# Two-layer block: windowed attention, SwiGLU, state-space mixer, mixture of experts

A Trainium2 kernel in raw Bass, and a series of changes to it. Each change is traced through the code, then its result is given.

The sync engine streams weight tiles through the `RAW`-slot ring `raw`; for all but some of the `ada_w` tiles, the scalar engine rounds the tile into `w_hi`, the vector engine puts the remainder into `w_lo`, and the tensor engine multiplies both parts into three `acc` pairs in PSUM. Transposes and small products are numbered as pieces. Piece c uses `xb[c % 2]`: the tensor engine raises `xb_full` when it is filled, and the engine that empties it raises `xb_done[c % 2]`, which `open_piece` waits for before it fills that bank again. For the attention stage a table of relative biases goes through DRAM into `bias_rev`, and `bias_turn` multiplies it by `reversal` so that `bias_in` can copy it into `bias` for `unit_scores`. SBUF buffers sit at fixed offsets and share bytes across stages, `bias_rev` with `a_hi` and `a_lo` among them, so semaphore counts and each engine's own program order keep their uses apart.

## The inputs

The reference program's inputs, by name, type and shape:

~~~text
x: float32 [1, 256, 1024]
c: float32 [1, 1024]
ada_w: float32 [2, 1024, 6144]
ada_b: float32 [2, 6144]
norm_gain: float32 [2, 2, 1024]
rel_bias: float32 [32, 16]
attn_w_qkv: float32 [1, 1024, 1536]
attn_q_gain: float32 [1, 64]
attn_k_gain: float32 [1, 64]
attn_sinks: float32 [1, 16]
attn_w_o: float32 [1, 1024, 1024]
ssm_w_in: float32 [1, 1024, 5152]
ssm_conv_w: float32 [1, 4, 3072]
ssm_conv_b: float32 [1, 3072]
ssm_dt_bias: float32 [1, 32]
ssm_a_log: float32 [1, 32]
ssm_d: float32 [1, 32]
ssm_norm_w: float32 [1, 2048]
ssm_w_out: float32 [1, 2048, 1024]
ffn_w_gu: float32 [1, 1024, 7168]
ffn_w_down: float32 [1, 3584, 1024]
moe_w_router: float32 [1, 1024, 8]
moe_w_gu: float32 [1, 8, 1024, 7168]
moe_w_down: float32 [1, 8, 3584, 1024]
~~~

## The kernel

This version passes the check below. Parts that the changes do not touch are left out, as marked.

~~~python
import math
import numpy as np
import concourse.bass as bass
from concourse import mybir
P = 128
D = 1024
SEQ = 256
T = SEQ // P
KD = D // P
HEADS, KV, HD = 16, 4, 64
GQ = HEADS // KV
QKV = (HEADS + 2 * KV) * HD
WINDOW, BUCKETS, MAXDIST = 128, 32, 128
DI = 2 * D
SH, SHD, SG, NS = 32, 64, 4, 128
HG = SH // SG
XBC = DI + 2 * SG * NS
NPROJ = DI + XBC + SH
TAPS = 4
CH = XBC // P
FF = 7 * D // 2
EXPERTS = 8
EPS = 1e-6
MASKED = -1e30
HALF = 512
TW = 1024
RAW = 12
SPLIT = 4
FJ = FF // HALF
FK = FF // P
BODY = FJ * KD + FK
LEAD = 3
assert BODY % RAW == 0 and BODY % SPLIT == 0
IS_SCALE = (0, 1, 0, 0, 1, 0)
MOD_SLOT = ((0, 1, 2, 3, 4, 5), (0, 1, 2, 3, 4, 6))
def bucket_of(dist):
    exact = BUCKETS // 2
    if dist < exact:
        return dist
    return min(BUCKETS - 1, exact + int(math.log(dist / exact) / math.log(MAXDIST / exact) * (BUCKETS - exact)))
# ... lines 41 to 54 left out
def build(nc, A, out, square_in, table_in, overflow_at=P, debug=None):
    f32, f32r, i32, u32 = mybir.dt.float32, mybir.dt.float32r, mybir.dt.int32, mybir.dt.uint32
    ACT = mybir.ActivationFunctionType
    ALU = mybir.AluOpType
    AX = mybir.AxisListType
    top = [(nc.sbuf_base + 31) // 32 * 32]
    def place(name, shape, dtype=f32, at=None):
        size = int(np.prod(shape[1:])) * 4
        if at is None:
            at = top[0]
            top[0] += (size + 31) // 32 * 32
        return nc.alloc_sbuf_tensor_at(name, shape, dtype, offset=at)
    def area(size):
        top[0] += size
        return top[0] - size
# ... lines 70 to 73 left out
    A_AT = area(2 * KD * SEQ * 4)
    U_AT = area(2 * FK * SEQ * 4)
    mod = place("mod", [P, 7, D])
    S_AT = area(2 * D * 4)
    square = place("square", [P, 5, P])
    F_AT = area(4096)
# ... lines 80 to 90 left out
    ident, ones, tri, tri_strict, column = (square[:, n, :] for n in range(5))
    rel_rows = place("rel_rows", [BUCKETS, HEADS], f32, A_AT + 512)
    vec_rows = place("vec_rows", [P, P], f32, A_AT)
    a_hi = place("a_hi", [P, KD, SEQ], f32r, A_AT)
    a_lo = place("a_lo", [P, KD, SEQ], f32r, A_AT + KD * SEQ * 4)
    ada = place("ada", [P, 2, D], f32, S_AT)
    hm = place("hm", [P, T, D], f32, S_AT)
    h_hi = place("h_hi", [P, FK, SEQ], f32r, U_AT)
    h_lo = place("h_lo", [P, FK, SEQ], f32r, U_AT + FK * SEQ * 4)
    h = place("h", [P, T, HALF], f32, F_AT)
    qkv = place("qkv", [P, T, QKV], f32, U_AT)
    bias = place("bias", [P, HEADS, 2 * P], f32, U_AT + 12288)
    bias_rev = place("bias_rev", [P, KV, GQ, 2 * P], f32, A_AT)
    BIAS_PLACE = (0, 2, 1, 3)
    reversal = mod[:, 6, 0:P]
    q_t = place("q_t", [P, KD, SEQ], f32, U_AT + 28672)
    k_t = place("k_t", [P, KV, SEQ], f32, U_AT + 36864)
    sc = place("sc", [P, 2, GQ * 2 * P], f32, U_AT + 40960)
    qk_square = place("qk_square", [P, (HEADS + KV) * HD], f32, U_AT + 40960)
    p_t = [place("p_t0", [P, 1, GQ * P], f32, U_AT + 53248), place("p_t1", [P, 2, GQ * P], f32, U_AT + 49152)]
    k2 = place("k2", [P, T, KV, 2, HD], f32, U_AT + 53248)
    sinks = place("sinks", [P, HEADS], f32, F_AT)
    qk_gain = place("qk_gain", [P, 2, HD], f32, F_AT + 64)
    relb = place("relb", [BUCKETS + 1, HEADS], f32, F_AT + 576)
    table = place("table", [BUCKETS + 1, 3 * P], f32, F_AT + 640)
    reltab = place("reltab", [HEADS, 3 * P], f32, F_AT + 2176)
    NQK = HEADS + KV
    qk_ss = place("qk_ss", [P, NQK], f32, F_AT + 3712)
    stat = place("stat", [P, 2, 4, GQ], f32, F_AT + 3808)
    z_s = place("z_s", [P, T, DI], f32, U_AT)
    xbc = place("xbc", [P, T, XBC], f32, U_AT + 16384)
# ... lines 122 to 143 left out
    EH = FK * P * 4
# ... lines 145 to 163 left out
    acc = [nc.alloc_psum_tensor(f"acc{n}", [P, 2 * HALF], f32) for n in range(3)]
    xb = [nc.alloc_psum_tensor(f"xb{n}", [P, HALF], f32) for n in range(2)]
    rel_dram = nc.dram_tensor("rel_scratch", (HEADS, 3 * P), f32, kind="Internal").ap()
    def r32(ap):
        return ap.bitcast(f32)
# ... lines 169 to 197 left out
                         "yroot", "yn_ready"))
    t_hi_ready, t_lo_ready, tw_in, tw_exp, mask_ready, route_ready = (
        sem(n) for n in ("t_hi_ready", "t_lo_ready", "tw_in", "tw_exp", "mask_ready", "route_ready"))
    pick_ready, put_ready, yd_hi_ready, yd_lo_ready, final_step = (
        sem(n) for n in ("pick_ready", "put_ready", "yd_hi_ready", "yd_lo_ready", "final_step"))
    def ada_after(s):
        return (s + 1) * 6 * KD // BODY != s * 6 * KD // BODY
    n_ada = 6 * KD
    raw0, spl0, pc0, pr0 = {}, {}, {}, {}
    at = [0, 0, 0, 0]
    for stage, raws, splits, pieces, pairs in (
        ("start", 0, 0, 2, 0), ("ada", 2 * KD, 2 * KD, 0, 2), ("norm0", 0, 0, 4, 0),
        ("qkv", 12, 12, 0, 4), ("heads", 0, 0, 6 + 2, 0), ("attend", 4 * KD, 0, 20 + 6, 12),
        ("wo", KD, KD, 0, 2), ("norm1", 0, 0, 4, 0),
        ("ffn", BODY + n_ada, BODY, 2 * FJ + 16, 2 * FJ + 2), ("norm2", 0, 0, 4, 0),
        ("proj", 5 * KD, 5 * KD, 1, 10), ("conv", 0, 0, 22, 0), ("sums", 0, 0, 1, 0),
        ("ssd", 0, 0, 8, 16), ("ynorm", 0, 0, 8, 0), ("wout", 2 * KD, 2 * KD, 0, 2),
        ("norm3", 0, 0, 4, 0), ("route", 0, 0, 2, 0), ("moe", 0, 0, 0, 0),
    ):
        raw0[stage], spl0[stage], pc0[stage], pr0[stage] = at
        at = [a + b for a, b in zip(at, (raws, splits, pieces, pairs))]
    def body_pieces(mixture):
        after = {}
        for j in range(FJ):
            after.setdefault(KD * (j + 1) + 3, []).extend(("h", j, t) for t in range(1 if mixture else T))
# ... lines 223 to 241 left out
    PIECES = {False: body_pieces(False), True: body_pieces(True)}
    assert sum(len(v) for v in PIECES[True].values()) == 16
    assert sum(len(v) for v in PIECES[False].values()) == 2 * FJ + 16
    def pieces_read_after(mixture, s):
        last = s == BODY - 1
        found = list(PIECES[mixture].get(s - LEAD, []))
        if last:
            for later in range(s - LEAD + 1, BODY):
                found += PIECES[mixture].get(later, [])
        return found
    UNITS = [(g, b) for g in range(KV) for b in range(T)]
    PER_UNIT = 4 * KD // len(UNITS)
    def score_pair(u):
        return pr0["attend"] + 3 * (u // 2) + u % 2
    def ada_pair(c):
        return pr0["ada"] + c if c < 2 else pr0["attend"] + 3 * (c - 2) + 2
    att_piece, out_piece, bias_piece, n = {}, {}, {0: pc0["heads"] + 3}, pc0["attend"]
    for u, (g, b) in enumerate(UNITS):
        if u:
            out_piece[u - 1] = n
            n += 1
        att_piece[u] = n
        n += b + 1
        if u < KV - 1:
            bias_piece[u + 1] = n
            n += 2
    out_piece[len(UNITS) - 1] = n
    assert n + 1 == pc0["wo"]
    def turn_piece(t, part):
        return pc0["heads"] + 5 * t + part
    SUNITS = [(c, g) for c in range(T) for g in range(SG)]
    ssd_pair, n = {}, pr0["ssd"]
    for what in [("a", 0), ("a", 1)] + [w for u in range(8) for w in ([("y", u)] + ([("a", u + 2)] if u < 6 else []))]:
        ssd_pair[what] = n
        n += 1
    def full_no(n):
        return len(UNITS) + n - pr0["ssd"] + 1
    NCV = CH // 2
    CBACK = 10
    cv_piece, n = {}, pc0["conv"]
    for what in [("f", 0), ("f", 1)] + [w for q in range(NCV) for w in (([("b", q)] if q < CBACK else []) + ([("f", q + 2)] if q < NCV - 2 else []))]:
        cv_piece[what] = n
# ... lines 284 to 287 left out
    ROUND_PIECES = 4 + 16 * EXPERTS + 4
# ... lines 289 to 300 left out
        def raw_no(self, s):
            extra = 0 if self.mixture else s * n_ada // BODY
            return self.raw + s + extra
# ... lines 304 to 310 left out
        def full(self, j):
            return self.spl + KD * (j + 1) + self.e * BODY
    def rep(e, per):
        return e * per
    def swiglu_source(w_gu, w_down, s):
        if s < FJ * KD:
            j, k = divmod(s, KD)
            return w_gu[k * P:(k + 1) * P, :].rearrange("p (h n) -> p h n", h=2)[:, :, j * HALF:(j + 1) * HALF]
        k = s - FJ * KD
        return w_down[k * P:(k + 1) * P, :]
    block = nc.Block()
    with block:
        @block.sync
        def _(sp):
# ... lines 325 to 331 left out
            def row(src, n):
                return bass.AP(src.tensor, src.offset, [[0, P], [1, n]])
            sp.dma_start(square[:, :, :], square_in[:, 0:5 * P].rearrange("p (n m) -> p n m", n=5)).then_inc(ld_square, 16)
            sp.dma_start(reversal, square_in[:, 5 * P:6 * P]).then_inc(ld_square, 16)
            sp.dma_start(vec_rows[0:KD, :], A["c"].rearrange("b (k p) -> (b k) p", p=P)).then_inc(ld_vecs, 16)
            sp.dma_start(vec_rows[KD:KD + TAPS * CH, :], A["ssm_conv_w"][0].rearrange("t (k p) -> (t k) p", p=P)).then_inc(ld_vecs, 16)
# ... lines 338 to 343 left out
            sp.dma_start(w_r[:, :, :], A["moe_w_router"][0].rearrange("(k p) n -> p k n", p=P)).then_inc(ld_router, 16)
            sp.dma_start(sinks[:, :], row(A["attn_sinks"], HEADS)).then_inc(ld_att, 16)
            sp.dma_start(qk_gain[:, 0, :], row(A["attn_q_gain"], HD)).then_inc(ld_att, 16)
            sp.dma_start(qk_gain[:, 1, :], row(A["attn_k_gain"], HD)).then_inc(ld_att, 16)
            def ada_load(layer, no, i):
                c, k = divmod(i, KD)
                load(no, A["ada_w"][layer, k * P:(k + 1) * P, c * D:(c + 1) * D])
            no = 0
            for i in range(2 * KD):
                ada_load(0, no, i)
                no += 1
                if i == KD:
                    for half in range(2):
                        sp.dma_start(mod[:, 1 + 3 * half, :], row(A["norm_gain"][0, half:half + 1, :], D)).then_inc(ld_gain, 16)
                    sp.wait_ge(xb_done[1], 1)
                    sp.dma_start(rel_dram, reltab[:, :]).then_inc(st_rel, 16)
            w = A["attn_w_qkv"][0]
            for k in range(KD):
                load(no, w[k * P:(k + 1) * P, 0:D])
                no += 1
            for k in range(0, KD, 2):
                load(no, w[k * P:(k + 2) * P, D:QKV].rearrange("(h p) n -> p h n", h=2))
                no += 1
            for i in range(2 * KD, 6 * KD):
                if i == 2 * KD + RAW:
                    sp.wait_ge(st_rel, 16)
                    sp.wait_ge(w_used, spl0["heads"])
                    for g in range(KV):
                        sp.dma_start(bias_rev[:, BIAS_PLACE[g], :, :],
                                     bass.AP(rel_dram.tensor, g * GQ * 3 * P, [[1, P], [3 * P, GQ], [1, 2 * P]])).then_inc(ld_bias, 16)
                ada_load(0, no, i)
                no += 1
            for k in range(KD):
                load(no, A["attn_w_o"][0, k * P:(k + 1) * P, :])
                no += 1
            if debug == "x0":
                sp.wait_ge(x_ready, 1)
                sp.dma_start(out[0].rearrange("(t p) n -> p t n", p=P), x[:, :, :]).then_inc(st_out, 16)
                sp.wait_ge(st_out, 16)
                return
            n = 0
            for s in range(BODY):
# ... lines 386 to 407 left out
            sp.wait_ge(norm_free, 1)
            sp.dma_start(mod[:, 0:2, :], bass.AP(A["ssm_norm_w"].tensor, 0, [[0, P], [1, DI]])).then_inc(ld_norm, 16)
            for k in range(2 * KD):
                load(no, A["ssm_w_out"][0, k * P:(k + 1) * P, :])
# ... lines 412 to 418 left out
            def experts(rnd):
                with sp.Fori(0, EXPERTS) as e:
                    for s in range(BODY):
                        load(raw0["moe"] + rnd * EXPERTS * BODY + s,
                             swiglu_source(A["moe_w_gu"][0, e], A["moe_w_down"][0, e], s), e)
# ... lines 424 to 432 left out
        def _(act):
            steps = [0]
            def own(ins):
                steps[0] += 1
                ins.then_inc(act_step, 1)
                act.wait_ge(act_step, steps[0])
            def split_hi(no, w, e=0, per=0, per_raw=0):
                act.wait_ge(raw_ready[no % RAW], 16 * (no // RAW + 1) + rep(e, 16 * per_raw // RAW))
                if w >= SPLIT:
                    act.wait_ge(w_used, w - SPLIT + 1 + rep(e, per))
                act.activation(w_hi[:, w % SPLIT, :], raw[:, no % RAW, :], ACT.Copy).then_inc(hi_ready, 1)
            def piece(c):
                act.wait_ge(xb_full, c + 1)
                return xb[c % 2]
            def gemm(stage, evacuate, groups):
                i = 0
                pr = pr0[stage]
                def out_of(gi):
                    act.wait_ge(w_used, spl0[stage] + sum(groups[:gi + 1]))
                    evacuate(gi, pr + T * gi)
                for gi, n_tiles in enumerate(groups):
                    for k in range(n_tiles):
                        split_hi(raw0[stage] + i, spl0[stage] + i)
                        i += 1
                        if evacuate and gi and k == 1:
                            out_of(gi - 1)
                if evacuate:
                    out_of(len(groups) - 1)
            def norm(n, stage):
                if n == 0:
                    act.wait_ge(ld_x, 16)
                else:
                    act.wait_ge(x_ready, n)
                for t in range(T):
                    act.activation(hm[:, t, :], x[:, t, :], ACT.Square, accum_out=ss[:, t:t + 1]).then_inc(ss_ready, 1)
                act.wait_ge(ms_ready, n + 1)
                act.activation(rs[:, :], ms[:, :], ACT.Sqrt).then_inc(root_ready, 1)
                if n == 3:
                    for t in range(T):
                        act.wait_ge(hm_ready, T * n + t + 1)
                        act.activation(t_hi[:, t, :], hm[:, t, :], ACT.Copy).then_inc(t_hi_ready, 1)
                for t in range(T):
                    for hf in range(2):
                        b = piece(pc0[stage] + 2 * t + hf)
                        act.activation(a_hi[:, 4 * hf:4 * hf + 4, t * P:(t + 1) * P],
                                       b[:, :].rearrange("p (k m) -> p k m", k=4), ACT.Copy).then_inc(xb_hi, 1)
            b = piece(0)
            act.activation(vecs[:, :], b[:, 0:P], ACT.Copy).then_inc(xb_done[0], 1)
            act.wait_ge(xb_done[0], 1)
            act.activation(cond[:, :], vecs[:, 0:KD], ACT.Silu).then_inc(cond_ready, 1)
            act.wait_ge(cond_ready, 1)
            act.activation(cond_hi[:, :], cond[:, :], ACT.Copy).then_inc(cond_ready, 1)
            b = piece(1)
            act.activation(reltab[:, :], b[0:HEADS, 0:3 * P], ACT.Copy).then_inc(xb_done[1], 1)
            def ada_hi(first, n):
                for i in range(first, first + n):
                    split_hi(raw0["ada"] + i, spl0["ada"] + i)
            ada_hi(0, 2 * KD)
            norm(0, "norm0")
            def qkv_out(g, pr):
                lo, n = (0, D) if g == 0 else (D, QKV - D)
                for t in range(T):
                    act.activation(qkv[:, t, lo:lo + n], acc[(pr + t) % 3][:, 0:n], ACT.Copy).then_inc(acc_done[(pr + t) % 3], 1)
            gemm("qkv", qkv_out, (KD, KD // 2))
            pr = pr0["qkv"]
            for q in range(3):
                act.wait_ge(acc_done[q], len([m for m in range(pr + 4) if m % 3 == q]))
            act.sem_inc(qkv_ready, 1)
            for t in range(T):
                if t:
                    act.wait_ge(qk_ms, t)
                act.activation(qk_square[:, :], qkv[:, t, 0:NQK * HD], ACT.Square).then_inc(qk_sq, 1)
                act.wait_ge(qk_ms, t + 1)
                act.activation(qk_ss[:, :], qk_ss[:, :], ACT.Sqrt).then_inc(qk_root, 1)
            def bias_in(g):
                for m in range(2):
                    n, c = 2 * g + m, bias_piece[g] + m
                    b = piece(c)
                    act.activation(bias[:, 2 * n:2 * n + 2, :], b[:, :].rearrange("p (k m) -> p k m", k=2), ACT.Copy).then_inc(xb_done[c % 2], 1)
            for t in range(T):
                for part in range(3):
                    c = turn_piece(t, part)
                    b = piece(c)
                    dst = k_t[:, :, t * P:(t + 1) * P] if part == 2 else q_t[:, 4 * part:4 * part + 4, t * P:(t + 1) * P]
                    act.activation(dst, b[:, :].rearrange("p (k m) -> p k m", k=4), ACT.Copy).then_inc(xb_done[c % 2], 1)
                if t == 0:
                    bias_in(0)
            def exps(u):
                g, blk = UNITS[u]
                w = P * (blk + 1)
                act.wait_ge(max_ready, u + 1)
                for i in range(GQ):
                    act.activation(sc[:, u % 2, i * w:(i + 1) * w], sc[:, u % 2, i * w:(i + 1) * w], ACT.Exp,
                                   bias=stat[:, u % 2, 1, i:i + 1], accum_out=stat[:, u % 2, 2, i:i + 1])
                act.activation(stat[:, u % 2, 3, :], stat[:, u % 2, 3, :], ACT.Exp).then_inc(exp_ready, 1)
            def probs_out(u):
                g, blk = UNITS[u]
                for kc in range(blk + 1):
                    c = att_piece[u] + kc
                    b = piece(c)
                    act.activation(p_t[blk][:, kc, :], b[:, :], ACT.Copy).then_inc(xb_done[c % 2], 1)
            def heads_hi(u):
                g, blk = UNITS[u]
                b = piece(out_piece[u])
                act.activation(a_hi[:, 2 * g:2 * g + 2, blk * P:(blk + 1) * P],
                               b[:, 0:2 * P].rearrange("p (k m) -> p k m", k=2), ACT.Copy).then_inc(xb_hi, 1)
            exps(0)
            for u in range(8):
                if u:
                    heads_hi(u - 1)
                if u < 7:
                    exps(u + 1)
                probs_out(u)
                if u < KV - 1:
                    bias_in(u + 1)
            heads_hi(7)
            gemm("wo", None, (KD,))
            if debug == "x0":
                return
            norm(1, "norm1")
            def body(B):
                e = B.e
                for s in range(BODY):
                    split_hi(B.raw_no(s), B.spl + s, e, BODY, BODY)
                    if B.mixture and s == 2:
                        act.wait_ge(w_used, B.full(-1))
                        act.activation(yd_hi[:, :], acc[2][:, :], ACT.Copy).then_inc(yd_hi_ready, 1)
                    j, k = divmod(s, KD)
                    if 1 <= j <= FJ and k == 2:
# ... lines 562 to 564 left out
                    for c, kind, *which in pieces_read_after(B.mixture, s):
                        c += B.pc
                        if kind == "h":
                            act.wait_ge(xb_full, c + 1 + rep(e, 16))
                            j, t = which
                            dst = (e_hi if B.mixture else h_hi)[:, 4 * j:4 * j + 4, t * P:(t + 1) * P]
                            act.activation(dst, xb[c % 2][:, :].rearrange("p (k m) -> p k m", k=4), ACT.Copy).then_inc(xb_hi, 1)
                        elif kind == "put":
                            act.wait_ge(xb_full, c + 1 + rep(e, 16))
                            act.activation(put[:, :, :], xb[c % 2][:, 0:T * P].rearrange("p (t m) -> p t m", t=T),
                                           ACT.Copy).then_inc(xb_done[c % 2], 1)
                        elif kind == "gather" and which[0] == 0:
                            act.wait_ge(xb_full, c + 1 + rep(e, 16))
                            q = which[1]
                            act.activation(g_hi[:, 4 * q:4 * q + 4, :], xb[c % 2][:, :].rearrange("p (k m) -> p k m", k=4),
                                           ACT.Copy).then_inc(xb_done[c % 2], 1)
            body(Body(False))
            if debug == "x1":
                return
            norm(2, "norm2")
            def proj_out(g, pr):
                for t in range(T):
                    n = pr + t
                    if g < 2:
                        act.activation(z_s[:, t, g * TW:(g + 1) * TW], acc[n % 3][:, :], ACT.Silu).then_inc(acc_done[n % 3], 1)
                    else:
                        act.activation(xbc[:, t, (g - 2) * TW:(g - 1) * TW], acc[n % 3][:, :], ACT.Copy).then_inc(acc_done[n % 3], 1)
            gemm("proj", proj_out, (KD,) * 5)
            for q in range(3):
                act.wait_ge(acc_done[q], len([m for m in range(pr0["ssd"]) if m % 3 == q]))
            act.sem_inc(xbc_ready, 1)
            def conv_in(q):
                b = piece(cv_piece["f", q])
                if q < 2:
                    act.wait_ge(u_ready, 1)
                act.activation(u_pad[:, q % 2, :, TAPS - 1:TAPS - 1 + SEQ], b[:, :].rearrange("p (k m) -> p k m", k=2),
                               ACT.Copy).then_inc(xb_done[cv_piece["f", q] % 2], 1)
            conv_in(0)
            conv_in(1)
            for q in range(NCV):
# ... lines 605 to 609 left out
                if q < CBACK:
                    c = cv_piece["b", q]
                    b = piece(c)
                    act.activation(xbc[:, :, 2 * P * q:2 * P * (q + 1)], b[:, :].rearrange("p (t m) -> p t m", t=T),
                                   ACT.Copy).then_inc(xb_done[c % 2], 1)
            act.wait_ge(dtv_ready, 1)
            own(act.activation(dt_e[:, :, :], dt[:, :, :], ACT.Abs))
# ... lines 617 to 622 left out
            def y_square(u):
                c, g = SUNITS[u]
                act.wait_ge(y_ready, u + 1)
                act.wait_ge(yss_ready, u)
                act.activation(y_sq[:, :], xbc[:, c, 512 * g:512 * (g + 1)], ACT.Square, accum_out=yss[:, c, g:g + 1]).then_inc(yss_ready, 1)
# ... lines 628 to 637 left out
            for n in range(8):
# ... lines 639 to 641 left out
                act.activation(y_hi[:, 4 * q:4 * q + 4, t * P:(t + 1) * P], b[:, :].rearrange("p (k m) -> p k m", k=4),
                               ACT.Copy).then_inc(xb_hi, 1)
            gemm("wout", None, (2 * KD,))
            if debug == "x2":
# ... lines 646 to 649 left out
            def first_gather(rnd):
                for q in range(2):
                    c = pc0["moe"] + rnd * ROUND_PIECES + q
                    b = piece(c)
                    act.activation(g_hi[:, 4 * q:4 * q + 4, :], b[:, :].rearrange("p (k m) -> p k m", k=4),
                                   ACT.Copy).then_inc(xb_done[c % 2], 1)
            def experts(rnd):
                first_gather(rnd)
                with act.Fori(0, EXPERTS) as e:
                    body(Body(True, e, rnd))
                act.wait_ge(w_used, spl0["moe"] + (rnd + 1) * EXPERTS * BODY)
                act.activation(yd_hi[:, :], acc[2][:, :], ACT.Copy).then_inc(yd_hi_ready, 1)
            experts(0)
            most = act.value_load(flag[0:1, 0:1], min_val=0, max_val=SEQ)
# ... lines 664 to 666 left out
        def _(dve):
            steps = [0]
            def own(ins):
                steps[0] += 1
                ins.then_inc(dve_step, 1)
                dve.wait_ge(dve_step, steps[0])
            def split_lo(no, w, e=0):
                dve.wait_ge(hi_ready, w + 1 + rep(e, BODY))
                dve.tensor_tensor(w_lo[:, w % SPLIT, :], raw[:, no % RAW, :], r32(w_hi[:, w % SPLIT, :]), ALU.subtract).then_inc(raw_used, 1)
# ... lines 676 to 692 left out
            def piece_lo(c, dst, m=4):
                lows[0] += 1
                dve.wait_ge(xb_hi, lows[0])
                d_hi, d_lo = dst
                dve.tensor_tensor(d_lo, xb[c % 2][:, :].rearrange("p (k m) -> p k m", k=m), r32(d_hi), ALU.subtract).then_inc(xb_done[c % 2], 1)
            def norm(n, stage):
                layer, half = divmod(n, 2)
                sh, g = (mod[:, MOD_SLOT[layer][3 * half + q], :] for q in range(2))
                dve.wait_ge(ss_ready, T * (n + 1))
                dve.tensor_scalar(ms[:, :], ss[:, :], 1.0 / D, EPS, ALU.mult, ALU.add).then_inc(ms_ready, 1)
                dve.wait_ge(root_ready, n + 1)
                own(dve.reciprocal(rs[:, :], rs[:, :]))
                for t in range(T):
                    own(dve.scalar_tensor_tensor(hm[:, t, :], x[:, t, :], rs[:, t:t + 1], g, ALU.mult, ALU.mult))
                    dve.tensor_tensor(hm[:, t, :], hm[:, t, :], sh, ALU.add).then_inc(hm_ready, 1)
                if n == 3:
                    dve.wait_ge(hm_ready, T * n + T)
                    for t in range(T):
                        dve.wait_ge(t_hi_ready, t + 1)
                        dve.tensor_tensor(t_lo[:, t, :], hm[:, t, :], r32(t_hi[:, t, :]), ALU.subtract).then_inc(t_lo_ready, 1)
                for t in range(T):
                    for hf in range(2):
                        part = (slice(None), slice(4 * hf, 4 * hf + 4), slice(t * P, (t + 1) * P))
                        piece_lo(pc0[stage] + 2 * t + hf, (a_hi[part], a_lo[part]))
# ... lines 717 to 726 left out
            def gemm(stage, groups):
                for i in range(sum(groups)):
                    split_lo(raw0[stage] + i, spl0[stage] + i)
# ... lines 730 to 749 left out
            def ada_rows_stand(*groups):
                for c in groups:
                    n = ada_pair(c)
                    dve.wait_ge(acc_done[n % 3], n // 3 + 1)
# ... lines 754 to 763 left out
            for t in range(T):
# ... lines 765 to 768 left out
                own(dve.reciprocal(qk_ss[:, :], qk_ss[:, :]))
                v = qkv[:, t, 0:NQK * HD].rearrange("p (h d) -> p h d", d=HD)
                own(dve.tensor_tensor(v, v, qk_ss[:, :].unsqueeze(2).to_broadcast([P, NQK, HD]), ALU.mult))
                dve.tensor_tensor(v[:, 0:HEADS, :], v[:, 0:HEADS, :],
                                  qk_gain[:, 0:1, :].to_broadcast([P, HEADS, HD]), ALU.mult).then_inc(qk_ready, 1)
                for twice in range(2):
                    dve.tensor_tensor(k2[:, t, :, twice, :], v[:, HEADS:NQK, :],
                                      qk_gain[:, 1:2, :].to_broadcast([P, KV, HD]), ALU.mult).then_inc(qk_ready, 1)
            def unit_scores(u):
                g, blk = UNITS[u]
                w = P * (blk + 1)
                n = score_pair(u)
                if blk == 0:
                    for c in (bias_piece[g], bias_piece[g] + 1):
                        dve.wait_ge(xb_done[c % 2], c // 2 + 1)
                dve.wait_ge(acc_full, u + 1)
                s3 = sc[:, u % 2, 0:GQ * w].rearrange("p (i m) -> p i m", i=GQ)
                sink = sinks[:, GQ * g:GQ * (g + 1)].rearrange("p (i o) -> p o i", o=2)
                top_, exit_ = (stat[:, u % 2, q, :].rearrange("p (o i) -> p o i", o=2) for q in (0, 3))
                for o in range(2):
                    own(dve.scalar_tensor_tensor(s3[:, 2 * o:2 * o + 2, :],
                                                 acc[n % 3][:, o * HALF:o * HALF + 2 * w].rearrange("p (i m) -> p i m", i=2), HD ** -0.5,
                                                 bias[:, GQ * g + 2 * o:GQ * g + 2 * o + 2, (1 - blk) * P:2 * P], ALU.mult, ALU.add))
                dve.sem_inc(acc_done[n % 3], 1)
                own(dve.reduce_max(stat[:, u % 2, 0, :], s3, axis=AX.X))
                own(dve.tensor_tensor(top_, top_, sink, ALU.max))
                own(dve.tensor_scalar(stat[:, u % 2, 1, :], stat[:, u % 2, 0, :], -1.0, None, ALU.mult))
                dve.tensor_tensor(exit_, sink, top_, ALU.subtract).then_inc(max_ready, 1)
            def unit_probs(u):
                g, blk = UNITS[u]
                w = P * (blk + 1)
                dve.wait_ge(exp_ready, u + 1)
                s3 = sc[:, u % 2, 0:GQ * w].rearrange("p (i m) -> p i m", i=GQ)
                total = stat[:, u % 2, 0, :]
                own(dve.tensor_tensor(total, stat[:, u % 2, 2, :], stat[:, u % 2, 3, :], ALU.add))
                own(dve.reciprocal(total, total))
                dve.tensor_tensor(s3, s3, total.unsqueeze(2).to_broadcast([P, GQ, w]), ALU.mult).then_inc(p_ready, 1)
            def heads_lo(u):
                g, blk = UNITS[u]
                c = out_piece[u]
                lows[0] += 1
                dve.wait_ge(xb_hi, lows[0])
                part = (slice(None), slice(2 * g, 2 * g + 2), slice(blk * P, (blk + 1) * P))
                dve.tensor_tensor(a_lo[part], xb[c % 2][:, 0:2 * P].rearrange("p (k m) -> p k m", k=2), r32(a_hi[part]),
                                  ALU.subtract).then_inc(xb_done[c % 2], 1)
            unit_scores(0)
            for u in range(8):
                if u < 7:
                    if u:
                        dve.wait_ge(xb_full, att_piece[u - 1] + UNITS[u - 1][1] + 1)
                    unit_scores(u + 1)
                unit_probs(u)
                if u:
                    heads_lo(u - 1)
                for i in range(PER_UNIT * u, PER_UNIT * (u + 1)):
                    c, k = divmod(i, KD)
                    ada_tile(raw0["attend"] + i, k, c % 2)
                if u and u % 2 == 0:
                    ada_row(1 + u // 2)
# ... lines 828 to 874 left out
            def gates(B, j, t):
                if not B.mixture:
                    return T * j + t + 1
                return T * FJ + B.rnd * EXPERTS * FJ + j + 1 + rep(B.e, FJ)
            def h_highs(B, j, t):
                if not B.mixture:
                    return highs_ffn + T * j + t + 1
                return highs_moe + B.rnd * EXPERTS * FJ + j + 1 + rep(B.e, FJ)
            def build_pick(col, rnd):
                for t in range(T):
                    dve.tensor_scalar(pick[:, t, :], column, slot_of[:, t, bass.ds(col, 1)],
                                      None, ALU.is_equal).then_inc(pick_ready, 1)
            def scatter_sum(c, t, hf, col, e=0):
                dve.wait_ge(xb_full, c + 1 + rep(e, 16))
                dve.wait_ge(xb_done[c % 2], c // 2 + rep(e, 8))
                dst = y_sum[:, t, hf * HALF:(hf + 1) * HALF]
                dve.scalar_tensor_tensor(dst, xb[c % 2][:, :], comb[:, t, bass.ds(col, 1)], dst, ALU.mult, ALU.add).then_inc(xb_done[c % 2], 1)
            highs_ffn = lows[0]
            body(Body(False))
# ... lines 894 to 946 left out
            def heads_of(row_, g):
                return row_[:, HG * g:HG * (g + 1)].unsqueeze(2)
# ... lines 949 to 1087 left out
        def _(pe):
            def open_piece(c, e=0, per=0):
                if c >= 2:
                    pe.wait_ge(xb_done[c % 2], c // 2 + rep(e, per // 2))
                return xb[c % 2]
            def open_pair(q, used):
                if not isinstance(used, int) or used:
                    pe.wait_ge(acc_done[q], used)
                return acc[q]
# ... lines 1097 to 1115 left out
            def gemm(stage, groups, lhs):
                i = 0
                for gi, tiles in enumerate(groups):
                    pr = pr0[stage] + T * gi
                    pairs = [((pr + t) % 3, (pr + t) // 3) for t in range(T)]
                    for n, parts in enumerate(tiles):
                        weight_tile(spl0[stage] + i, parts, pairs, lhs, T, n == 0, n == len(tiles) - 1, no=raw0[stage] + i)
                        i += 1
            def wide(k):
                return [(k, 0, 0), (k, HALF, HALF)]
            def turn(c, src, n):
                b = open_piece(c)
                for m in range(n):
                    mm = pe.transpose(b[:, m * P:(m + 1) * P], src(m), ident)
                mm.then_inc(xb_full, 1)
            def norm(n, stage):
                for t in range(T):
                    pe.wait_ge(hm_ready, T * n + t + 1)
                    for hf in range(2):
                        turn(pc0[stage] + 2 * t + hf, lambda m: hm[:, t, (4 * hf + m) * P:(4 * hf + m + 1) * P], 4)
                for q in range(2):
                    pe.wait_ge(xb_done[q], pieces_on(q, pc0[stage] + 4))
            def pieces_on(q, c):
                return (c + 1 - q) // 2
# ... lines 1140 to 1143 left out
            pe.wait_ge(ld_tab, 32)
            pe.matmul(xb[1][0:HEADS, 0:3 * P], relb[:, :], table[:, :], start=True, stop=True).then_inc(xb_full, 1)
            pe.wait_ge(ld_rows, 32)
            def ada_group(layer, c, pc, raws):
                pe.wait_ge(raw_used, raws)
                for n in range(4 if IS_SCALE[c] else 2):
                    one_ada(layer, c, n, pc + n)
# ... lines 1151 to 1164 left out
            HALVES = (slice(0, HALF), slice(HALF, 2 * HALF))
# ... lines 1166 to 1171 left out
            def ada_sum(c):
                ada_bias(c)
                pe.wait_ge(raw_used, raw0["attend"] + (c - 1) * KD)
                for cols in HALVES:
                    mm = pe.matmul(acc[ada_pair(c) % 3][:, cols], ones, ada[:, c % 2, cols], start=False, stop=True)
                mm.then_inc(ada_ready, 1)
            def ada_tiles():
                for i in range(2 * KD):
                    c, k = divmod(i, KD)
                    no, w, pair = raw0["ada"] + i, spl0["ada"] + i, ada_pair(c)
                    if k == 0:
                        ada_bias(c)
                    pe.wait_ge(hi_ready, w + 1)
                    halves = [(acc[pair % 3][:, cols], w_hi[:, w % SPLIT, cols], w_lo[:, w % SPLIT, cols])
                              for cols in HALVES]
                    for part in (cond_hi, cond_lo):
                        for o, hi, lo in halves:
                            pe.matmul(o, part[:, k:k + 1].to_broadcast([P, P]), hi, start=False, stop=False)
                    pe.wait_ge(raw_used, no + 1)
                    for o, hi, lo in halves:
                        mm = pe.matmul(o, cond_hi[:, k:k + 1].to_broadcast([P, P]), lo, start=False, stop=k == KD - 1)
                    mm.then_inc(w_used, 1)
            pe.wait_ge(cond_ready, 3)
            ada_tiles()
            norm(0, "norm0")
            gemm("qkv", [[wide(k) for k in range(KD)], [[(k, 0, 0), (k + 1, 0, HALF)] for k in range(0, KD, 2)]], (a_hi, a_lo))
            def bias_turn(g):
                for m in range(2):
                    pe.matmul(open_piece(bias_piece[g] + m)[:, :], reversal,
                              bias_rev[:, BIAS_PLACE[g], 2 * m:2 * m + 2, :].rearrange("p k m -> p (k m)"),
                              start=True, stop=True).then_inc(xb_full, 1)
            for t in range(T):
                pe.wait_ge(qk_ready, 3 * t + 3)
                for part in range(2):
                    turn(turn_piece(t, part), lambda m: qkv[:, t, (4 * part + m) * P:(4 * part + m + 1) * P], 4)
                turn(turn_piece(t, 2), lambda m: k2[:, t, m].rearrange("p a d -> p (a d)"), 4)
                if t == 0:
                    pe.wait_ge(ld_bias, 16 * KV)
                    bias_turn(0)
            for q in range(2):
                pe.wait_ge(xb_done[q], pieces_on(q, pc0["attend"]))
            def scores(u):
                g, blk = UNITS[u]
                w = P * (blk + 1)
                n = score_pair(u)
                o = open_pair(n % 3, n // 3)
                for i in range(GQ):
                    hh = HD * (i % 2)
                    at_ = HALF * (i % 2) + w * (i // 2)
                    mm = pe.matmul(o[:, at_:at_ + w], q_t[hh:hh + HD, (GQ * g + i) // 2, blk * P:(blk + 1) * P],
                                   k_t[hh:hh + HD, g, 0:w], start=True, stop=True)
                mm.then_inc(acc_full, 1)
            def turn_probs(u):
                g, blk = UNITS[u]
                w = P * (blk + 1)
                pe.wait_ge(p_ready, u + 1)
                for kc in range(blk + 1):
                    turn(att_piece[u] + kc, lambda m: sc[:, u % 2, m * w + kc * P:m * w + (kc + 1) * P], GQ)
            def attend(u):
                g, blk = UNITS[u]
                for kc in range(blk + 1):
                    c = att_piece[u] + kc
                    pe.wait_ge(xb_done[c % 2], c // 2 + 1)
                o = open_piece(out_piece[u])
                for odd in range(2):
                    for kc in range(blk + 1):
                        probs = p_t[blk][:, kc, 2 * P * odd:2 * P * (odd + 1)].rearrange("p (i m) -> p i m", i=2)
                        mm = pe.matmul(o[HD * odd:HD * (odd + 1), 0:2 * P].rearrange("p (i m) -> p i m", i=2),
                                       qkv[:, kc, D + KV * HD + g * HD:D + KV * HD + (g + 1) * HD], probs,
                                       start=kc == 0, stop=kc == blk)
                mm.then_inc(xb_full, 1)
            scores(0)
            scores(1)
            for u in range(8):
                if u:
                    attend(u - 1)
                    if u < 7:
                        scores(u + 1)
                turn_probs(u)
                if u < KV - 1:
                    bias_turn(u + 1)
                if u and u % 2 == 0:
                    ada_sum(1 + u // 2)
            attend(7)
            ada_sum(5)
            for q in range(2):
                pe.wait_ge(xb_done[q], pieces_on(q, pc0["wo"]))
            gemm("wo", [[wide(k) for k in range(KD)]], (a_hi, a_lo))
            if debug == "x0":
                return
            norm(1, "norm1")
            def body(B):
                e = B.e
# ... lines 1265 to 1313 left out
            def scatter(c, t, hf, e, per):
                b = open_piece(c, e, per)
                cols = slice(hf * HALF, (hf + 1) * HALF)
                pe.matmul(b[:, :], put[:, t, :], yd_hi[:, cols], start=True, stop=False)
                pe.matmul(b[:, :], put[:, t, :], yd_lo[:, cols], start=False, stop=True).then_inc(xb_full, 1)
            def gather(c, low, hf, e, per, rnd):
                if low == 0 and hf == 0:
# ... lines 1321 to 1348 left out
            def conv_in(q):
                turn(cv_piece["f", q], lambda m: xbc[:, m % 2, (2 * q + m // 2) * P:(2 * q + m // 2 + 1) * P], 4)
# ... lines 1351 to 1368 left out
            def unit_in(u):
# ... lines 1370 to 1377 left out
                b = open_piece(pc)
                pe.matmul(b[:, 0:P], b_t[:, g, c * P:(c + 1) * P], c_t[:, g, c * P:(c + 1) * P], start=True, stop=True).then_inc(xb_full, 1)
            def unit_out(u):
                c, g = SUNITS[u]
# ... lines 1382 to 1421 left out
            pe.matmul(b[:, 2 * EXPERTS:3 * EXPERTS], ones, msk[:, 0, :], start=True, stop=False)
            pe.matmul(b[:, 2 * EXPERTS:3 * EXPERTS], ones, msk[:, 1, :], start=False, stop=True).then_inc(xb_full, 1)
            def experts(rnd):
                pe.wait_ge(route_ready, rnd + 1)
# ... lines 1426 to 1437 left out
_INS = ["x", "c", "ada_w", "ada_b", "norm_gain", "rel_bias", "attn_w_qkv", "attn_q_gain", "attn_k_gain",
        "attn_sinks", "attn_w_o", "ssm_w_in", "ssm_conv_w", "ssm_conv_b", "ssm_dt_bias", "ssm_a_log",
        "ssm_d", "ssm_norm_w", "ssm_w_out", "ffn_w_gu", "ffn_w_down", "moe_w_router", "moe_w_gu", "moe_w_down"]
def kernel(**inputs):
# ... lines 1442 to 1447 left out
    A = {name: nc.dram_tensor(f"in_{name}", a.shape, f32, kind="ExternalInput").ap() for name, a in arrays.items()}
    out = nc.dram_tensor("out", (1, SEQ, D), f32, kind="ExternalOutput").ap()
# ... lines 1450 to 1453 left out
~~~

## The check

Each version is built for the chip and then run in the instruction-level simulator with its race detector on. The run must end, and the outputs must be finite and agree with the reference within bounds. A version can fail by a data race (a PSUM bank conflict among them), a semaphore race, a deadlock, NaN or inf, wrong values, a read of memory that it has not written, or a refusal by the build. The simulator fills memory that was never written with NaN and refuses most reads of bytes that still belong to an earlier tile.

## Change 1, to the kernel above

~~~diff
--- before.py
+++ after.py
@@ -100,8 +100,7 @@
     h = place("h", [P, T, HALF], f32, F_AT)
     qkv = place("qkv", [P, T, QKV], f32, U_AT)
     bias = place("bias", [P, HEADS, 2 * P], f32, U_AT + 12288)
-    bias_rev = place("bias_rev", [P, KV, GQ, 2 * P], f32, A_AT)
-    BIAS_PLACE = (0, 2, 1, 3)
+    bias_rev = place("bias_rev", [P, HEADS, 2 * P], f32, A_AT)
     reversal = mod[:, 6, 0:P]
     q_t = place("q_t", [P, KD, SEQ], f32, U_AT + 28672)
     k_t = place("k_t", [P, KV, SEQ], f32, U_AT + 36864)
@@ -368,9 +367,7 @@
                 if i == 2 * KD + RAW:
                     sp.wait_ge(st_rel, 16)
                     sp.wait_ge(w_used, spl0["heads"])
-                    for g in range(KV):
-                        sp.dma_start(bias_rev[:, BIAS_PLACE[g], :, :],
-                                     bass.AP(rel_dram.tensor, g * GQ * 3 * P, [[1, P], [3 * P, GQ], [1, 2 * P]])).then_inc(ld_bias, 16)
+                    sp.dma_start(bias_rev[:, :, :], bass.AP(rel_dram.tensor, 0, [[1, P], [3 * P, HEADS], [1, 2 * P]])).then_inc(ld_bias, 16)
                 ada_load(0, no, i)
                 no += 1
             for k in range(KD):
@@ -1197,8 +1194,9 @@
             gemm("qkv", [[wide(k) for k in range(KD)], [[(k, 0, 0), (k + 1, 0, HALF)] for k in range(0, KD, 2)]], (a_hi, a_lo))
             def bias_turn(g):
                 for m in range(2):
+                    n = 2 * g + m
                     pe.matmul(open_piece(bias_piece[g] + m)[:, :], reversal,
-                              bias_rev[:, BIAS_PLACE[g], 2 * m:2 * m + 2, :].rearrange("p k m -> p (k m)"),
+                              bias_rev[:, 2 * n:2 * n + 2, :].rearrange("p k m -> p (k m)"),
                               start=True, stop=True).then_inc(xb_full, 1)
             for t in range(T):
                 pe.wait_ge(qk_ready, 3 * t + 3)
@@ -1206,7 +1204,7 @@
                     turn(turn_piece(t, part), lambda m: qkv[:, t, (4 * part + m) * P:(4 * part + m + 1) * P], 4)
                 turn(turn_piece(t, 2), lambda m: k2[:, t, m].rearrange("p a d -> p (a d)"), 4)
                 if t == 0:
-                    pe.wait_ge(ld_bias, 16 * KV)
+                    pe.wait_ge(ld_bias, 16)
                     bias_turn(0)
             for q in range(2):
                 pe.wait_ge(xb_done[q], pieces_on(q, pc0["attend"]))
~~~

The change lays `bias_rev` out in plain head order, fills it with one DMA in place of four, and lowers the wait on `ld_bias` to 16. Two things are to be checked: whether `ld_bias` at 16 shows all of `bias_rev` landed before `bias_turn(0)`, and whether `heads_hi` and `heads_lo` write `a_hi` and `a_lo` only after `bias_turn` has read the `bias_rev` bytes beneath.

The single DMA carries `.then_inc(ld_bias, 16)`, and its source pattern `[[1, P], [3 * P, HEADS], [1, 2 * P]]` covers all 16 heads. The Trainium skill's page "DMA: Bandwidth & Descriptors" says that the full 16 means all data has landed. `pe.wait_ge(ld_bias, 16)` therefore shows a complete `bias_rev`, and this place holds.

`bias_rev` fills 16384 bytes from `A_AT`: `a_hi` lies under the first 8192, `a_lo` under the rest. In head order group g starts at byte 4096g, so groups 0 and 1 lie in `a_hi`. `heads_hi(0)` waits for `xb_full` at 18, past their pieces 9, 10, 15 and 16. Group 2 starts at 8192, exactly where `a_lo` starts.

`heads_lo(0)` writes `a_lo[:, 0:2, 0:128]`, the first halves of heads 8 and 9, and releases piece 17. In `turn_probs(1)`, `open_piece(19)` needs `xb_done[1]` at 9, which counts piece 17. `bias_turn(2)` comes after it, so its first matmul reads `bias_rev` bytes that `a_lo` has already overwritten.

Verdict: it reads memory that it has not written, or goes out of bounds.

Result: the version read memory that it had not written, or went out of bounds.

~~~text
RuntimeError: Attempt to read data for sbuf tensor bias_rev_78 (id: 35) accessed memory that's potentially conflicting with
  - a_lo_70 (line 66, 
~~~

## Change 2, to the kernel above

~~~diff
--- before.py
+++ after.py
@@ -100,8 +100,7 @@
     h = place("h", [P, T, HALF], f32, F_AT)
     qkv = place("qkv", [P, T, QKV], f32, U_AT)
     bias = place("bias", [P, HEADS, 2 * P], f32, U_AT + 12288)
-    bias_rev = place("bias_rev", [P, KV, GQ, 2 * P], f32, A_AT)
-    BIAS_PLACE = (0, 2, 1, 3)
+    bias_rev = place("bias_rev", [P, HEADS, 2 * P], f32, A_AT)
     reversal = mod[:, 6, 0:P]
     q_t = place("q_t", [P, KD, SEQ], f32, U_AT + 28672)
     k_t = place("k_t", [P, KV, SEQ], f32, U_AT + 36864)
@@ -207,7 +206,7 @@
     at = [0, 0, 0, 0]
     for stage, raws, splits, pieces, pairs in (
         ("start", 0, 0, 2, 0), ("ada", 2 * KD, 2 * KD, 0, 2), ("norm0", 0, 0, 4, 0),
-        ("qkv", 12, 12, 0, 4), ("heads", 0, 0, 6 + 2, 0), ("attend", 4 * KD, 0, 20 + 6, 12),
+        ("qkv", 12, 12, 0, 4), ("heads", 0, 0, 6 + 8, 0), ("attend", 4 * KD, 0, 20, 12),
         ("wo", KD, KD, 0, 2), ("norm1", 0, 0, 4, 0),
         ("ffn", BODY + n_ada, BODY, 2 * FJ + 16, 2 * FJ + 2), ("norm2", 0, 0, 4, 0),
         ("proj", 5 * KD, 5 * KD, 1, 10), ("conv", 0, 0, 22, 0), ("sums", 0, 0, 1, 0),
@@ -255,20 +254,15 @@
         return pr0["attend"] + 3 * (u // 2) + u % 2
     def ada_pair(c):
         return pr0["ada"] + c if c < 2 else pr0["attend"] + 3 * (c - 2) + 2
-    att_piece, out_piece, bias_piece, n = {}, {}, {0: pc0["heads"] + 3}, pc0["attend"]
+    att_piece, out_piece, n = {}, {}, pc0["attend"]
     for u, (g, b) in enumerate(UNITS):
         if u:
             out_piece[u - 1] = n
             n += 1
         att_piece[u] = n
         n += b + 1
-        if u < KV - 1:
-            bias_piece[u + 1] = n
-            n += 2
     out_piece[len(UNITS) - 1] = n
     assert n + 1 == pc0["wo"]
-    def turn_piece(t, part):
-        return pc0["heads"] + 5 * t + part
     SUNITS = [(c, g) for c in range(T) for g in range(SG)]
     ssd_pair, n = {}, pr0["ssd"]
     for what in [("a", 0), ("a", 1)] + [w for u in range(8) for w in ([("y", u)] + ([("a", u + 2)] if u < 6 else []))]:
@@ -368,9 +362,7 @@
                 if i == 2 * KD + RAW:
                     sp.wait_ge(st_rel, 16)
                     sp.wait_ge(w_used, spl0["heads"])
-                    for g in range(KV):
-                        sp.dma_start(bias_rev[:, BIAS_PLACE[g], :, :],
-                                     bass.AP(rel_dram.tensor, g * GQ * 3 * P, [[1, P], [3 * P, GQ], [1, 2 * P]])).then_inc(ld_bias, 16)
+                    sp.dma_start(bias_rev[:, :, :], bass.AP(rel_dram.tensor, 0, [[1, P], [3 * P, HEADS], [1, 2 * P]])).then_inc(ld_bias, 16)
                 ada_load(0, no, i)
                 no += 1
             for k in range(KD):
@@ -504,19 +496,16 @@
                 act.activation(qk_square[:, :], qkv[:, t, 0:NQK * HD], ACT.Square).then_inc(qk_sq, 1)
                 act.wait_ge(qk_ms, t + 1)
                 act.activation(qk_ss[:, :], qk_ss[:, :], ACT.Sqrt).then_inc(qk_root, 1)
-            def bias_in(g):
-                for m in range(2):
-                    n, c = 2 * g + m, bias_piece[g] + m
-                    b = piece(c)
-                    act.activation(bias[:, 2 * n:2 * n + 2, :], b[:, :].rearrange("p (k m) -> p k m", k=2), ACT.Copy).then_inc(xb_done[c % 2], 1)
             for t in range(T):
                 for part in range(3):
-                    c = turn_piece(t, part)
+                    c = pc0["heads"] + 7 * t + part
                     b = piece(c)
                     dst = k_t[:, :, t * P:(t + 1) * P] if part == 2 else q_t[:, 4 * part:4 * part + 4, t * P:(t + 1) * P]
                     act.activation(dst, b[:, :].rearrange("p (k m) -> p k m", k=4), ACT.Copy).then_inc(xb_done[c % 2], 1)
-                if t == 0:
-                    bias_in(0)
+                for n in range(4 * t, 4 * t + 4):
+                    c = pc0["heads"] + 7 * t + 3 + n % 4
+                    b = piece(c)
+                    act.activation(bias[:, 2 * n:2 * n + 2, :], b[:, :].rearrange("p (k m) -> p k m", k=2), ACT.Copy).then_inc(xb_done[c % 2], 1)
             def exps(u):
                 g, blk = UNITS[u]
                 w = P * (blk + 1)
@@ -543,8 +532,6 @@
                 if u < 7:
                     exps(u + 1)
                 probs_out(u)
-                if u < KV - 1:
-                    bias_in(u + 1)
             heads_hi(7)
             gemm("wo", None, (KD,))
             if debug == "x0":
@@ -778,9 +765,6 @@
                 g, blk = UNITS[u]
                 w = P * (blk + 1)
                 n = score_pair(u)
-                if blk == 0:
-                    for c in (bias_piece[g], bias_piece[g] + 1):
-                        dve.wait_ge(xb_done[c % 2], c // 2 + 1)
                 dve.wait_ge(acc_full, u + 1)
                 s3 = sc[:, u % 2, 0:GQ * w].rearrange("p (i m) -> p i m", i=GQ)
                 sink = sinks[:, GQ * g:GQ * (g + 1)].rearrange("p (i o) -> p o i", o=2)
@@ -1195,19 +1179,16 @@
             ada_tiles()
             norm(0, "norm0")
             gemm("qkv", [[wide(k) for k in range(KD)], [[(k, 0, 0), (k + 1, 0, HALF)] for k in range(0, KD, 2)]], (a_hi, a_lo))
-            def bias_turn(g):
-                for m in range(2):
-                    pe.matmul(open_piece(bias_piece[g] + m)[:, :], reversal,
-                              bias_rev[:, BIAS_PLACE[g], 2 * m:2 * m + 2, :].rearrange("p k m -> p (k m)"),
-                              start=True, stop=True).then_inc(xb_full, 1)
             for t in range(T):
                 pe.wait_ge(qk_ready, 3 * t + 3)
                 for part in range(2):
-                    turn(turn_piece(t, part), lambda m: qkv[:, t, (4 * part + m) * P:(4 * part + m + 1) * P], 4)
-                turn(turn_piece(t, 2), lambda m: k2[:, t, m].rearrange("p a d -> p (a d)"), 4)
-                if t == 0:
-                    pe.wait_ge(ld_bias, 16 * KV)
-                    bias_turn(0)
+                    turn(pc0["heads"] + 7 * t + part, lambda m: qkv[:, t, (4 * part + m) * P:(4 * part + m + 1) * P], 4)
+                turn(pc0["heads"] + 7 * t + 2, lambda m: k2[:, t, m].rearrange("p a d -> p (a d)"), 4)
+                pe.wait_ge(ld_bias, 16)
+                for n in range(4 * t, 4 * t + 4):
+                    pe.matmul(open_piece(pc0["heads"] + 7 * t + 3 + n % 4)[:, :], reversal,
+                              bias_rev[:, 2 * n:2 * n + 2, :].rearrange("p k m -> p (k m)"),
+                              start=True, stop=True).then_inc(xb_full, 1)
             for q in range(2):
                 pe.wait_ge(xb_done[q], pieces_on(q, pc0["attend"]))
             def scores(u):
@@ -1248,8 +1229,6 @@
                     if u < 7:
                         scores(u + 1)
                 turn_probs(u)
-                if u < KV - 1:
-                    bias_turn(u + 1)
                 if u and u % 2 == 0:
                     ada_sum(1 + u // 2)
             attend(7)
~~~

The change loads `bias_rev` in one DMA, moves every bias turn into the heads stage, renumbers the pieces and removes the vector engine's `xb_done` wait from `unit_scores`. Two things are to be checked: whether every copy into `bias` is ordered before `unit_scores` reads it, and whether the tensor and scalar engines use the same piece numbers, matching the `xb_full` and `xb_done` counts.

The scalar engine copies heads 0–7 from pieces 9–12 and heads 8–15 from pieces 16–19, each copy raising `xb_done[c % 2]`. Ahead of `scores(0)` the tensor engine runs `pe.wait_ge(xb_done[q], pieces_on(q, pc0["attend"]))`. With `pc0["attend"]` at 6 + 14 = 20 that is 10 on each semaphore: even pieces 0–18 and odd pieces 1–19. Only then does `scores(0)` raise `acc_full`, and every `unit_scores` waits for `acc_full` at u + 1. All eight copies reach the vector engine through that chain, without a wait of its own.

Both engines number the turns `pc0["heads"] + 7 * t + part`, giving 6–8 and 13–15, and the bias pieces `+ 3 + n % 4`, giving 9–12 and 16–19. The tensor engine fills 6 to 19 in order, and the scalar engine empties them in the same order. The attend stage takes 12 probability and 8 output pieces from 20, so the last is 39 and `assert n + 1 == pc0["wo"]` holds at 40. All `bias_rev` reads precede piece 21, for which `heads_hi(0)` waits before it writes `a_hi`.

Verdict: it passes the check.

Result: the version passed the check.

## Change 3, on top of change 2

~~~diff
--- before.py
+++ after.py
@@ -787,6 +787,8 @@
                 own(dve.tensor_tensor(total, stat[:, u % 2, 2, :], stat[:, u % 2, 3, :], ALU.add))
                 own(dve.reciprocal(total, total))
                 dve.tensor_tensor(s3, s3, total.unsqueeze(2).to_broadcast([P, GQ, w]), ALU.mult).then_inc(p_ready, 1)
+            for q in range(2):
+                dve.wait_ge(xb_done[q], (pc0["attend"] + 1 - q) // 2)
             def heads_lo(u):
                 g, blk = UNITS[u]
                 c = out_piece[u]
~~~

The change adds, between the definitions of `unit_probs` and `heads_lo`, one vector-engine wait on each `xb_done` semaphore for the pieces numbered below `pc0["attend"]`. Two things are to be checked: whether those pieces can all complete while the vector engine stands at the wait, and whether all eight copies into `bias` are ordered before the `unit_scores` calls that read them.

`pc0["attend"]` is 20, so the new lines wait for 10 on `xb_done[0]` and 10 on `xb_done[1]`, all of pieces 0–19. The tensor engine has passed pieces 0–5 at the end of `norm(0, "norm0")`. The scalar engine empties 6–19, needing only `xb_full`. The tensor engine fills them once `ld_bias` is at 16 and `qk_ready` at 3 and then 6, and the vector loop over t raises `qk_ready` before the wait. Past the wait the first vector instruction is the `acc_full` wait of `unit_scores(0)`, fed by `scores(0)`, which already stands behind `pieces_on(q, pc0["attend"])`, the same 10 and 10. The wait can always be met.

The copies into `bias` use pieces 9–12 for heads 0–7 and 16–19 for heads 8–15. Four of them have even numbers and four odd, all below 20, so each is counted in the two tens. `unit_scores` for group g reads heads 4g to 4g + 3 and runs only after those counts. The chain through `acc_full` orders the same eight copies a second time.

Verdict: it passes the check.

Result: the version passed the check.
